# A change to a kernel

A Trainium2 kernel in Tile. Each change is traced through the code before it is run; then its result is given, and at the end why.

## The reference

~~~python
import jax, jax.numpy as jnp
from jax import lax
import numpy as np
D_MODEL = 1024
BATCH = 1
SEQ = 1024
DEPTH = 2
N_META = 16
HEAD_DIM = 64
A_Q_HEADS = D_MODEL // HEAD_DIM
A_KV_HEADS = A_Q_HEADS // 4
IDX_HEADS = 8
IDX_DIM = 64
B_HEADS = D_MODEL // HEAD_DIM
D_FF = 4 * D_MODEL
BLOCK = 128
TOPK_MAX = 256
ROPE_THETA = 10000.0
EPS = 1e-6
N_A = DEPTH // 2
N_B = DEPTH - N_A
A_Q_W = A_Q_HEADS * HEAD_DIM
A_KV_W = A_KV_HEADS * HEAD_DIM
IDX_Q_W = IDX_HEADS * IDX_DIM
A_SPLITS = (A_Q_W, A_Q_W + A_KV_W, A_Q_W + 2 * A_KV_W,
            A_Q_W + 2 * A_KV_W + IDX_Q_W, A_Q_W + 2 * A_KV_W + IDX_Q_W + IDX_DIM)
A_IN_W = A_SPLITS[-1] + IDX_HEADS
B_W = B_HEADS * HEAD_DIM
KV_IN_W = 2 * B_W + B_HEADS
kernel_name = "yoco_dsa_fox_hybrid"
def rms_norm(x, g):
    xf = x.astype(jnp.float32)
    y = xf * lax.rsqrt(jnp.mean(xf * xf, axis=-1, keepdims=True) + EPS)
    return (y * g.astype(jnp.float32)).astype(x.dtype)
def rope_tables(T, dim):
    inv = 1.0 / (ROPE_THETA ** (jnp.arange(0, dim, 2, dtype=jnp.float32) / dim))
    ang = jnp.arange(T, dtype=jnp.float32)[:, None] * inv[None, :]
    return jnp.cos(ang), jnp.sin(ang)
def rope(x, cos, sin):
    x1, x2 = jnp.split(x, 2, axis=-1)
    c = cos[None, :, None, :]
    s = sin[None, :, None, :]
    return jnp.concatenate([x1 * c - x2 * s, x1 * s + x2 * c], axis=-1).astype(x.dtype)
def sq_relu_mlp(x, w1, w2):
    h = jax.nn.relu(x @ w1)
    return (h * h) @ w2
def dsa_attention(h, w_in, q_gain, k_gain, w_out, cos, sin, topk):
    B, T, _ = h.shape
    R = A_Q_HEADS // A_KV_HEADS
    nblk = T // BLOCK
    q, k, v, qi, ki, wi = jnp.split(h @ w_in, list(A_SPLITS), axis=-1)
    q = rope(rms_norm(q.reshape(B, T, A_Q_HEADS, HEAD_DIM), q_gain), cos, sin)
    k = rope(rms_norm(k.reshape(B, T, A_KV_HEADS, HEAD_DIM), k_gain), cos, sin)
    v = v.reshape(B, T, A_KV_HEADS, HEAD_DIM)
    qi = rope(qi.reshape(B, T, IDX_HEADS, IDX_DIM), cos, sin)
    ki = rope(ki[:, :, None, :], cos, sin)[:, :, 0, :]
    wi = wi.astype(jnp.float32) * (IDX_HEADS ** -0.5 * IDX_DIM ** -0.5)
    qb = q.reshape(B, nblk, BLOCK, A_KV_HEADS, R, HEAD_DIM)
    qib = qi.reshape(B, nblk, BLOCK, IDX_HEADS, IDX_DIM)
    wib = wi.reshape(B, nblk, BLOCK, IDX_HEADS)
    key_pos = jnp.arange(T)
    scale = HEAD_DIM ** -0.5
    def per_seq(args):
        qb_s, qib_s, wib_s, k_s, v_s, ki_s = args
        def per_block(bargs):
            blk, q_blk, qi_blk, w_blk = bargs
            qpos = blk * BLOCK + jnp.arange(BLOCK)
            causal = key_pos[None, :] <= qpos[:, None]
            logits = jnp.einsum('qhd,sd->qhs', qi_blk, ki_s,
                                preferred_element_type=jnp.float32)
            score = jnp.einsum('qh,qhs->qs', w_blk, jax.nn.relu(logits))
            score = jnp.where(causal, score, -jnp.inf)
            _, idx = lax.top_k(score, topk)
            valid = idx <= qpos[:, None]
            k_sel = k_s[idx]
            v_sel = v_s[idx]
            s = jnp.einsum('qgrd,qkgd->qgrk', q_blk, k_sel,
                           preferred_element_type=jnp.float32) * scale
            s = jnp.where(valid[:, None, None, :], s, -jnp.inf)
            p = jax.nn.softmax(s, axis=-1).astype(v_s.dtype)
            return jnp.einsum('qgrk,qkgd->qgrd', p, v_sel)
        return lax.map(per_block, (jnp.arange(nblk), qb_s, qib_s, wib_s))
    o = lax.map(per_seq, (qb, qib, wib, k, v, ki))
    return o.reshape(B, T, A_Q_W) @ w_out
def shared_kv(h, w_kv, f_bias, k_gain):
    B, T, _ = h.shape
    k, v, fl = jnp.split(h @ w_kv, [B_W, 2 * B_W], axis=-1)
    k = rms_norm(k.reshape(B, T, B_HEADS, HEAD_DIM), k_gain)
    v = v.reshape(B, T, B_HEADS, HEAD_DIM)
    log_f = jax.nn.log_sigmoid(fl.astype(jnp.float32) + f_bias.astype(jnp.float32))
    c = jnp.cumsum(log_f, axis=1).transpose(0, 2, 1)
    return k, v, c
def fox_attention(h, w_q, q_gain, w_out, k, v, c):
    B, T, _ = h.shape
    q = rms_norm((h @ w_q).reshape(B, T, B_HEADS, HEAD_DIM), q_gain)
    scale = HEAD_DIM ** -0.5
    outs = []
    for blk in range(T // BLOCK):
        q0, q1 = blk * BLOCK, (blk + 1) * BLOCK
        s = jnp.einsum('bqhd,bshd->bhqs', q[:, q0:q1], k[:, :q1],
                       preferred_element_type=jnp.float32) * scale
        decay = c[:, :, q0:q1, None] - c[:, :, None, :q1]
        causal = jnp.arange(q0, q1)[:, None] >= jnp.arange(q1)[None, :]
        s = jnp.where(causal, s + decay, -jnp.inf)
        p = jax.nn.softmax(s, axis=-1).astype(v.dtype)
        outs.append(jnp.einsum('bhqs,bshd->bqhd', p, v[:, :q1]))
    o = jnp.concatenate(outs, axis=1)
    return o.reshape(B, T, B_W) @ w_out
def setup_inputs(seed: int = 0) -> dict:
    key = jax.random.key(seed)
    ks = jax.random.split(key, 18)
    def dense(k, shape, fan_in, scale=1.0):
        return jax.random.normal(k, shape, jnp.float32) * (scale * fan_in ** -0.5)
    def gain(k, shape):
        return 1.0 + 0.02 * jax.random.normal(k, shape, jnp.float32)
    kv_kv = dense(ks[11], (D_MODEL, 2 * B_W), D_MODEL)
    kv_f = dense(ks[17], (D_MODEL, B_HEADS), D_MODEL, 0.25)
    return {
        "x": jax.random.normal(ks[0], (BATCH, SEQ, D_MODEL), jnp.float32),
        "meta_tokens": jax.random.normal(ks[1], (N_META, D_MODEL), jnp.float32),
        "attn_norm": gain(ks[2], (DEPTH, D_MODEL)),
        "mlp_norm": gain(ks[3], (DEPTH, D_MODEL)),
        "mlp_w1": dense(ks[4], (DEPTH, D_MODEL, D_FF), D_MODEL),
        "mlp_w2": dense(ks[5], (DEPTH, D_FF, D_MODEL), D_FF),
        "a_w_in": dense(ks[6], (N_A, D_MODEL, A_IN_W), D_MODEL),
        "a_q_gain": gain(ks[7], (N_A, HEAD_DIM)),
        "a_k_gain": gain(ks[8], (N_A, HEAD_DIM)),
        "a_w_out": dense(ks[9], (N_A, A_Q_W, D_MODEL), A_Q_W),
        "kv_norm": gain(ks[10], (D_MODEL,)),
        "kv_w": jnp.concatenate([kv_kv, kv_f], axis=1),
        "kv_f_bias": jax.random.uniform(ks[12], (B_HEADS,), jnp.float32, 1.0, 4.0),
        "kv_k_gain": gain(ks[13], (HEAD_DIM,)),
        "b_w_q": dense(ks[14], (N_B, D_MODEL, B_W), D_MODEL),
        "b_q_gain": gain(ks[15], (N_B, HEAD_DIM)),
        "b_w_out": dense(ks[16], (N_B, B_W, D_MODEL), B_W),
    }
def reference(x, meta_tokens, attn_norm, mlp_norm, mlp_w1, mlp_w2,
              a_w_in, a_q_gain, a_k_gain, a_w_out,
              kv_norm, kv_w, kv_f_bias, kv_k_gain,
              b_w_q, b_q_gain, b_w_out):
    B, S, D = x.shape
    T = S + N_META
    Tp = -(-T // BLOCK) * BLOCK
    meta = jnp.broadcast_to(meta_tokens.astype(x.dtype)[None], (B, N_META, D))
    h = jnp.concatenate([meta, x], axis=1)
    h = jnp.pad(h, ((0, 0), (0, Tp - T), (0, 0)))
    cos, sin = rope_tables(Tp, HEAD_DIM)
    topk = min(TOPK_MAX, S // 4)
    shared = None
    for i in range(DEPTH):
        hn = rms_norm(h, attn_norm[i])
        if i < N_A:
            h = h + dsa_attention(hn, a_w_in[i], a_q_gain[i], a_k_gain[i], a_w_out[i],
                                  cos, sin, topk)
        else:
            if i == N_A:
                shared = shared_kv(rms_norm(h, kv_norm), kv_w, kv_f_bias, kv_k_gain)
            j = i - N_A
            h = h + fox_attention(hn, b_w_q[j], b_q_gain[j], b_w_out[j],
                                  shared[0], shared[1], shared[2])
        h = h + sq_relu_mlp(rms_norm(h, mlp_norm[i]), mlp_w1[i], mlp_w2[i])
    return h[:, N_META:N_META + S]
_drawn_inputs = setup_inputs
def setup_inputs(seed=0):
    import zlib
    import numpy as np
    out = dict(_drawn_inputs(seed))
    spreads = {}
    factors = {'attn_norm': 3.578,
     'a_q_gain': 8.0,
     'a_k_gain': 8.0,
     'kv_norm': 8.0,
     'kv_k_gain': 8.0,
     'b_q_gain': 8.0}
    for name, (base, spread) in spreads.items():
        noise = np.random.default_rng([zlib.crc32(name.encode()), seed]).standard_normal(out[name].shape)
        drawn = base * np.exp(spread * noise) if base else spread * noise
        out[name] = __import__('jax').numpy.asarray(drawn.astype(out[name].dtype))
    for name, factor in factors.items():
        out[name] = (out[name] * factor).astype(out[name].dtype)
    return out
~~~

## The kernel

This version passes the check below. Parts that the changes do not touch are left out, as marked.

~~~python
import math
from contextlib import ExitStack
from itertools import islice
import concourse.bass as bass
import concourse.tile as tile
from concourse import mybir
from concourse.masks import make_identity
from concourse._compat import with_exitstack
F32 = mybir.dt.float32
F32R = mybir.dt.float32r
I32 = mybir.dt.int32
AF = mybir.ActivationFunctionType
OP = mybir.AluOpType
PSUM = bass.MemoryType.PSUM
P = 128
D = 1024
NK = D // P
SEQ = 1024
NMETA = 16
T = SEQ + NMETA
NB = SEQ // P
NW = NB + 1
HD = 64
AH = 16
AG = 4
# ... lines 26 to 32 left out
QW, KW = 1024, 256
CH_A = ((0, 348), (348, 346), (694, 346))
CH_Q = ((NMETA, 342), (NMETA + 342, 342), (NMETA + 684, 340))
CH_B = ((NMETA, 512), (NMETA + 512, 512))
CH_V = ((0, NMETA + 256), (NMETA + 256, 256), (NMETA + 512, 256), (NMETA + 768, 256))
SQW = 348
LOOKB = 2
PACE = 1.0
LAGB = (6, 3)
FILLS = (5, 10, 7, 8)
BPB = (2, 2, 1, 1, 2, 2, 1, 1)
L = [NMETA + P * (b + 1) for b in range(NB)]
SC_OFF = {}
_o = 0
for _b in range(1, NB):
    SC_OFF[_b] = _o
    _o += L[_b]
SC_W = _o
# ... lines 51 to 56 stand in the diff
    size += size % 2
    out, s = [], 0
    while s < n:
        out.append((s, min(size, n - s)))
        s += size
    return out
@with_exitstack
def trunk(ctx: ExitStack, tc: tile.TileContext, x, meta_tokens, attn_norm, mlp_norm, mlp_w1, mlp_w2,
          a_w_in, a_q_gain, a_k_gain, a_w_out, kv_norm, kv_w, kv_f_bias, kv_k_gain,
          b_w_q, b_q_gain, b_w_out, rope_cos, rope_sin, out, dbg=None):
    nc = tc.nc
# ... lines 68 to 73 left out
    big = ctx.enter_context(tc.tile_pool(name="big", bufs=1))
# ... lines 75 to 94 left out
    for i, g in enumerate((a_q_gain[0], a_k_gain[0], kv_k_gain, b_q_gain[0])):
# ... lines 96 to 98 left out
    ng = cst.tile([P, 4, NK], F32, name="ng")
    for i, g in enumerate((mlp_norm[0], mlp_norm[1], kv_norm, attn_norm[1])):
# ... lines 101 to 103 left out
    def f32(ap):
        return ap.bitcast(F32)
    def split(hi, lo, src, pool=False):
        copy(hi, src)
        (nc.gpsimd if pool else nc.vector).tensor_tensor(lo, src, f32(hi), OP.subtract)
    n_w = [0]
    def w_tiles():
        n_w[0] += 1
        i = n_w[0]
        return (wp.tile([P, NK, P], F32, tag="wr", name=f"wr{i}"), wp.tile([P, NK, P], F32R, tag="wh", name=f"wh{i}"),
                wp.tile([P, NK, P], F32R, tag="wl", name=f"wl{i}"))
    def weights(w, c0, n, r0=0, gain=None, pool=False):
        raw, wh, wl = w_tiles()
        nc.sync.dma_start(raw[:, :, 0:n], w[r0:r0 + D, c0:c0 + n].rearrange("(k p) m -> p k m", p=P))
        if gain is not None:
            nc.gpsimd.tensor_tensor(raw[:, :, 0:n], raw[:, :, 0:n],
                                    gain.rearrange("p (k o) -> p k o", o=1).to_broadcast([P, NK, n]), OP.mult)
        split(wh[:, :, 0:n], wl[:, :, 0:n], raw[:, :, 0:n], pool)
        return wh, wl
    def wide_weights(w, c0, gain=None):
        out_ = []
        for half in range(2):
            raw, wh, wl = (t.rearrange("p k m -> p (k m)").rearrange("p (k m) -> p k m", k=NK // 2) for t in w_tiles())
            nc.sync.dma_start(raw, w[half * 512:half * 512 + 512, c0:c0 + 256].rearrange("(k p) m -> p k m", p=P))
            if gain is not None:
                g = gain[:, 4 * half:4 * half + 4]
                nc.gpsimd.tensor_tensor(raw, raw, g.rearrange("p (k o) -> p k o", o=1).to_broadcast([P, NK // 2, 256]),
                                        OP.mult)
            split(wh, wl, raw)
            out_.append((wh, wl))
        return out_
    def gemm(w, c0, n, xh, xl, chunks, evac, r0=0, gain=None, pool=False):
        wh, wl = weights(w, c0, n, r0, gain, pool)
        outs = [bank("pt" if n_w[0] % 2 else "ps") for _ in chunks]
        for k in range(NK):
            for j, (a, b) in enumerate(((wh, xh), (wh, xl), (wl, xh))):
                for o, (s, m) in zip(outs, chunks):
                    nc.tensor.matmul(o[0:n, 0:m], a[:, k, 0:n], b[:, k, s:s + m],
                                     start=(k == 0 and j == 0), stop=(k == NK - 1 and j == 2))
            if k == NK - 1:
                evac([(o, s, m) for o, (s, m) in zip(outs, chunks)])
            yield
    def gemm_c(w, c0, n, xh, xl, chunks, evac, gain=None, pool=False, fine=False):
        wh, wl = weights(w, c0, n, 0, gain, pool)
        post = None
        for s, m in chunks:
            o = bank()
            for k in range(NK):
                for j, (a, b) in enumerate(((wh, xh), (wh, xl), (wl, xh))):
                    nc.tensor.matmul(o[0:n, 0:m], a[:, k, 0:n], b[:, k, s:s + m],
                                     start=(k == 0 and j == 0), stop=(k == NK - 1 and j == 2))
                if fine and k in (2, 5):
# ... lines 156 to 158 left out
                    yield
# ... lines 160 to 162 left out
            yield
        if post is not None:
            post()
    def gemm_v(w, c0, xh, xl, evac, gain=None):
        ws = wide_weights(w, c0, gain)
        for t, (t0, n) in enumerate(WIN):
            o = bank()
            for half, (wh, wl) in enumerate(ws):
                for k in range(NK // 2):
                    for j, (a, b) in enumerate(((xh, wh), (xl, wh), (xh, wl))):
                        nc.tensor.matmul(o[:, 0:256], a[:, 4 * half + k, t0:t0 + P], b[:, k, :],
                                         start=(half == 0 and k == 0 and j == 0),
                                         stop=(half == 1 and k == NK // 2 - 1 and j == 2))
            evac(t, n, o)
            yield
    def weave(*gs):
        live = [[g[0], g[1], 0, g[2] if len(g) > 2 else 1.0] for g in gs]
        while live:
            x = min(live, key=lambda q: (q[2] + 0.5) / q[1] * q[3])
            if next(x[0], "end") == "end":
                live.remove(x)
            x[2] += 1
    def run(g):
        for _ in g:
            pass
    def pump(g, n):
        for _ in range(n):
            if next(g, "end") == "end":
                return False
        return True
    def chain(*gs):
        for g in gs:
            yield from g
    def alternate(a, b):
        live = True
        while live:
            live = False
            for g in (a, b):
                if next(g, "end") != "end":
                    live = True
                    yield
# ... lines 204 to 247 left out
    FULL = [P, NK, T]
    s3 = big.tile([P, IH, T], F32R, tag="A", name="qis")
    scb = big.tile(FULL, F32, tag="B", name="sc")
    sc = scb.rearrange("p k t -> p (k t)")
    spare = sc[:, SC_W:]
    eqb, rank = spare[:, 0:T], spare[:, T:2 * T]
    wi = spare[0:IH, T:2 * T]
    ajunk = spare[:, 2 * T:2 * T + L[6] // 2].bitcast(mybir.dt.bfloat16)
    sqa = spare[:, 2 * T + L[6] // 2:3 * T + L[6] // 2]
    bias0 = sqa
    def scs(b):
        return sc[:, SC_OFF[b]:SC_OFF[b] + L[b]]
    att_in = tc.alloc_tile_pool(name="att_in", bufs=1, reuse_waits="tile")
    tri = att_in.tile([P, P], F32, name="tri")
# ... lines 262 to 264 left out
    va = att_in.tile([P, NW, AG, P], F32R, name="va")
    ka = att_in.tile([P, AG // 2, T], F32, name="ka")
    s8 = att_in.tile([P, 3, NW * AH], F32, name="s8")
# ... lines 268 to 272 left out
    with tc.tile_pool(name="p0", bufs=6) as p0:
        gB = p0.tile([P, D], F32, name="gB", bufs=1)
        for t, (t0, n) in enumerate(WIN):
# ... lines 276 to 289 left out
            for c in range(2):
# ... lines 291 to 294 left out
                split(xh[:, 4 * c:4 * c + 4, t0:t0 + n], xl[:, 4 * c:4 * c + 4, t0:t0 + n], pt[:, :, 0:n])
    w_in = a_w_in[0]
    with tc.tile_pool(name="inw", bufs=2, reuse_waits="tile") as iw:
        rc = iw.tile([P, T], F32, name="rc", bufs=1)
        rs = iw.tile([P, T], F32, name="rs", bufs=1)
        nc.sync.dma_start(rc, rope_cos)
        nc.sync.dma_start(rs, rope_sin)
        def rope(src, dst, rows, name):
            rot = iw.tile([P, T], F32, tag="rot", name=f"rot{name}", bufs=1)
# ... lines 304 to 309 left out
        trifar = iw.tile([P, P], F32, name="trifar", bufs=1)
# ... lines 311 to 313 left out
        kih = iw.tile([P, T], F32R, name="kih", bufs=1)
        kil = iw.tile([P, T], F32R, name="kil", bufs=1)
        wsg = iw.tile([P, NB, IH], F32, name="wsg", bufs=1)
        wab = iw.tile([P, NB, IH], F32, name="wab", bufs=1)
        raws = {}
        def raw_tile(name, s):
            if s == 0:
                raws[name] = iw.tile([P, T], F32, tag="raw", name=f"raw_{name}")
# ... lines 322 to 324 left out
        def ki_evac(o, s, m):
# ... lines 326 to 331 left out
            split(kih[0:HD], kil[0:HD], raw[0:HD])
# ... lines 333 to 335 left out
            for b in range(1, NB):
                t0 = NMETA + P * b
                nc.tensor.transpose(wt[:, b * IH:b * IH + IH], wi[:, t0:t0 + P], ident[0:IH, 0:IH])
            wv = wt[:, IH:NB * IH].rearrange("p (b h) -> p b h", h=IH)
# ... lines 340 to 355 left out
        def k_evac(mi):
            def evac(o, s, m):
                raw = raw_tile(f"k{mi}", s)
                rest = head_norm(iw, o, s, m, G_AK, raw, sqa[:, s:], 1)
                def post():
                    rest()
                    if ends(s):
                        rope(raw, ka[:, mi], P, f"k{mi}")
                return post
            return evac
        def v_evac(t, n, o):
            split(va[0:n, t, :, 0:HD], va[0:n, t, :, HD:P], o[0:n, 0:KW].rearrange("p (g d) -> p g d", d=HD))
        rqb, qas = [], []
        def q_evac(mi):
            def evac(o, s, m):
                raw = raw_tile(f"q{mi}", s)
                nc.scalar.activation(sqa[:, s:s + m], o[:, 0:m], AF.Square)
                copy(raw[:, s:s + m], o[:, 0:m], G_AQ)
                if not ends(s):
                    return
                for t, (t0, n) in enumerate(WIN):
                    nc.tensor.matmul(rqb[0][:, t * AH + 2 * mi:t * AH + 2 * mi + 2], sqa[:, t0:t0 + P], sel2,
                                     start=True, stop=True)
                if mi == 0:
                    qas.append(big.tile(FULL, F32, tag="A", name="qa"))
                rope(raw, qas[0][:, mi], P, f"q{mi}")
            return evac
        def scores(b):
            sb = scs(b)
            t0 = NMETA + P * b
            for h in range(IH):
                for s, m in chunks_of(L[b]):
                    o = bank()
                    nc.tensor.matmul(o[:, 0:m], s3[:, h, t0:t0 + P], kih[:, s:s + m], start=True, stop=False)
                    nc.tensor.matmul(o[:, 0:m], s3[:, h, t0:t0 + P], kil[:, s:s + m], start=False, stop=True)
                    tm = iw.tile([P, 456], F32, tag="tm", name=f"tm{b}_{h}_{s}", bufs=2)
                    nc.scalar.activation(tm[:, 0:m], o[:, 0:m], AF.Relu, scale=wab[:, b, h:h + 1])
                    if h == 0:
                        nc.vector.tensor_scalar(sb[:, s:s + m], tm[:, 0:m], wsg[:, b, h:h + 1], None, OP.mult)
                    else:
                        nc.vector.scalar_tensor_tensor(sb[:, s:s + m], tm[:, 0:m], wsg[:, b, h:h + 1],
                                                       sb[:, s:s + m], OP.mult, OP.add)
# ... lines 398 to 409 stand in the diff
            nc.vector.tensor_scalar(eqb[:, 0:L[b]], scs(b), th, None, op, OP.add, accum_out=dst[:, b:b + 1])
        def threshold(b0, b1):
            bs = slice(b0, b1)
            on_act = [b for b in range(b0, b1) if b in ACT_SET]
            on_dve = [b for b in range(b0, b1) if b not in ACT_SET]
            for b in range(b0, b1):
                count(b, cnt[:, 0], 0.0, OP.is_ge)
            nc.vector.tensor_scalar(dlt[:, bs], cnt[:, 0, bs], float(TOPK), -1.0, OP.is_lt, OP.mult)
            nc.vector.tensor_scalar(cand[:, 0, bs], dlt[:, bs], 1 << 30, None, OP.bitwise_xor)
            nc.vector.tensor_scalar(one[:, bs], dlt[:, bs], 2.0, 1.0, OP.mult, OP.add)
            yield
            cur = 0
            for bit in range(30, -1, -1):
                nxt = (1 << (bit - 1)) if bit else 0
                cf = cand[:, cur].bitcast(F32)
                for b in on_act:
                    nc.scalar.activation(ajunk[:, 0:L[b]], scs(b), AF.Sign, bias=cf[:, b:b + 1], scale=-1.0,
                                         accum_out=cnt[:, cur, b:b + 1])
                nc.vector.tensor_scalar(flip[:, bs], cand[:, cur, bs], nxt, None, OP.bitwise_xor)
                for b in on_dve:
                    count(b, cnt[:, cur], cf[:, b:b + 1], OP.is_lt)
                nc.vector.tensor_tensor(dlt[:, bs], cnt[:, cur, bs], lim[:, bs], OP.is_gt)
                nc.vector.scalar_tensor_tensor(cand[:, 1 - cur, bs], dlt[:, bs], bit, flip[:, bs],
                                               OP.logical_shift_left, OP.bitwise_xor)
                cur = 1 - cur
                yield
            up = cand[:, 1 - cur]
            nc.vector.tensor_tensor(up[:, bs], cand[:, cur, bs], one[:, bs], OP.add)
            for b in range(b0, b1):
                count(b, cnt[:, 0], up.bitcast(F32)[:, b:b + 1], OP.is_ge)
            nc.vector.tensor_scalar(dlt[:, bs], cnt[:, 0, bs], float(TOPK), None, OP.is_ge)
            nc.vector.tensor_tensor(one[:, bs], one[:, bs], dlt[:, bs], OP.mult)
            nc.vector.tensor_tensor(cand[:, cur, bs], cand[:, cur, bs], one[:, bs], OP.add)
            th = cand[:, cur].bitcast(F32)
            yield
            for b in range(b0, b1):
                mask(b, th)
                yield
        def mask(b, th):
            sb = scs(b)
            n = L[b]
            t = th[:, b:b + 1]
            count(b, cnt[:, 0], t, OP.is_gt)
            nc.vector.tensor_scalar(eqb[:, 0:n], sb, t, None, OP.is_equal)
            nc.vector.tensor_tensor_scan(rank[:, 0:n], eqb[:, 0:n], eqb[:, 0:n], 0.0, OP.add, OP.max)
            nc.vector.tensor_scalar(cnt[:, 1, b:b + 1], cnt[:, 0, b:b + 1], -1.0, float(TOPK), OP.mult, OP.add)
            nc.vector.scalar_tensor_tensor(eqb[:, 0:n], rank[:, 0:n], cnt[:, 1, b:b + 1], eqb[:, 0:n],
                                           OP.is_le, OP.mult)
            nc.vector.scalar_tensor_tensor(rank[:, 0:n], sb, t, eqb[:, 0:n], OP.is_gt, OP.add)
            nc.gpsimd.tensor_scalar(sb, rank[:, 0:n], -NEG, NEG, OP.mult, OP.add)
            nc.gpsimd.tensor_tensor(sb[:, n - P:], sb[:, n - P:], tri, OP.add)
        def a_gemm(c0, n, evac):
            return gemm_c(w_in, c0, n, xh, xl, CH_A, evac, pool=True)
        run(a_gemm(QW + 2 * KW + 512, HD + IH, ki_evac))
        for mi in range(IH // 2):
            run(a_gemm(QW + 2 * KW + mi * P, P, qi_evac(mi)))
        run(chain(*[a_gemm(QW + mi * P, P, k_evac(mi)) for mi in range(2)]))
        weave((chain(*[scores(b) for b in range(1, 5)]), 16), (gemm_v(w_in, QW + KW, xh, xl, v_evac), 9))
        rqb.append(bank())
        thr = threshold(1, 5)
        weave((chain(*[scores(b) for b in range(5, NB)]), 12),
# ... lines 471 to 477 stand in the diff
        rsqrt_small(rv, ry, ry2)
        nc.vector.tensor_scalar(rv, ry, HD ** -0.5, None, OP.mult)
        nc.vector.tensor_scalar(ry2, ry, -(HD ** -0.5), None, OP.mult)
        sp8, sn8 = rv, ry2
        nc.vector.memset(bias0[:, 0:NMETA], 0.0)
        nc.vector.tensor_copy(bias0[:, NMETA:L[0]], tri)
    xp.release()
    if "qa" in dbg:
        nc.sync.dma_start(dbg["qa"], qa)
        nc.sync.dma_start(dbg["ka"], ka)
# ... lines 488 to 501 stand in the diff
            nc.gpsimd.tensor_tensor(qs[0:HD, 1::2], qb[HD:P], f32(qs[HD:P, 1::2]), OP.subtract)
            return qs
        def pv_out(po, g, t0, n, name):
            pov = po[:, 0:4 * n].rearrange("p (i e q) -> p i e q", i=2, e=2)
            for c0, e in ((0, 0), (HD, 1)):
                dst = qa[c0:c0 + HD, 2 * g:2 * g + 2, t0:t0 + n]
# ... lines 508 to 519 stand in the diff
            p3 = pm[:, 0:AH * M].rearrange("p (h s) -> p h s", s=M)
            o3 = o[0:M, 0:AH * M].rearrange("p (h s) -> p h s", s=M)
            st = aw.tile([M, 2, AH], F32, name="stm", bufs=1)
            tb = tri[0:M, 0:M].rearrange("p (o s) -> p o s", o=1).to_broadcast([M, AH, M])
            def bc(a):
                return a.rearrange("p (h o) -> p h o", o=1).to_broadcast([M, AH, M])
            nc.vector.tensor_tensor(p3, o3, bc(sp8[0:M, 0:AH]), OP.mult)
            nc.vector.tensor_tensor(p3, p3, tb, OP.add)
            nc.vector.reduce_max(st[:, 0], p3, axis=mybir.AxisListType.X)
            nc.vector.tensor_tensor(p3, p3, bc(st[:, 0]), OP.subtract)
            nc.scalar.activation(p3, p3, AF.Exp)
# ... lines 531 to 541 stand in the diff
                    nc.tensor.matmul(po[:, 0:4 * M], va[0:M, 0, g, :], th[:, v, 4 * g * M:4 * g * M + 4 * M],
# ... lines 543 to 549 stand in the diff
            bias = bias0 if b == 0 else scs(b)
            cs = chunks_of(n)
            mx = aw.tile([P, 4, 4], F32, tag="mx", name=f"mx{b}_{g}")
            nm = aw.tile([P, 4, 4], F32, tag="nm", name=f"nm{b}_{g}", bufs=3)
# ... lines 554 to 560 stand in the diff
                    o = bank()
                    for v in range(2):
                        nc.tensor.matmul(o[:, 0:m], qs[:, h, :], ks[:, g, v, s:s + m], start=(v == 0), stop=(v == 1))
                    dst = nm[:, 0, j:j + 1] if ci == len(cs) - 1 else mx[:, j, ci:ci + 1]
                    nc.vector.tensor_tensor_reduce(pj[:, s:s + m], o[:, 0:m], bias[:, s:s + m], 1.0,
                                                   2.0 * NEG if ci == 0 else mx[:, j, ci - 1:ci], OP.add, OP.max, dst)
                    yield
                if j % 2:
                    pair = slice(j - 1, j + 1)
                    nc.vector.tensor_tensor(nm[:, 1, pair], nm[:, 0, pair], sn8[:, w + j - 1:w + j + 1], OP.mult)
                    for i in (j - 1, j):
                        nc.scalar.activation(pr[i][:, 0:n], pr[i][:, 0:n], AF.Exp, bias=nm[:, 1, i:i + 1],
                                             scale=sp8[:, w + i:w + i + 1], accum_out=nm[:, 2, i:i + 1])
                    nc.vector.reciprocal(nm[:, 3, pair], nm[:, 2, pair])
                    for i in (j - 1, j):
                        nc.gpsimd.tensor_scalar(pr[i][:, 0:n], pr[i][:, 0:n], nm[:, 3, i:i + 1], 0.0, OP.mult, OP.add)
                    yield
        LOOK = 2
        def pv_stream(units):
            steps = [(b, g, pr, kb) for b, g, pr in units for kb in range(b + 2)]
            ths = {}
            def front(i):
                b, g, pr, kb = steps[i]
                rows = NMETA if kb == 0 else P
                c0 = 0 if kb == 0 else NMETA + P * (kb - 1)
                pt = bank("pt")
                for j in range(4):
                    nc.tensor.transpose(pt[:, j * P:j * P + P], pr[j][:, c0:c0 + P], ident)
                th = aw.tile([P, 2, 512], F32R, tag="th", name=f"th{b}_{g}_{kb}", bufs=3)
                split(th[0:rows, 0], th[0:rows, 1], pt[0:rows])
                ths[i] = th
            for i in range(LOOK):
                front(i)
            for i, (b, g, pr, kb) in enumerate(steps):
                if i + LOOK < len(steps):
                    front(i + LOOK)
                if kb == 0:
                    po = bank("po")
                rows = NMETA if kb == 0 else P
                th = ths.pop(i)
                for v in range(2):
                    nc.tensor.matmul(po, va[0:rows, kb, g, :], th[0:rows, v], start=(kb == 0 and v == 0),
                                     stop=(kb == b + 1 and v == 1))
# ... lines 604 to 621 stand in the diff
        nc.sync.dma_start(dbg["att"], qa)
    ep = tc.alloc_tile_pool(name="ep", bufs=1, reuse_waits="tile")
    def feed(h, mi, gain, s0, xh, xl, acc, name):
        sl = h[:, mi, s0:]
        if gain is None:
            split(xh[:, mi, s0:], xl[:, mi, s0:], sl)
        else:
            g = gain[:, mi:mi + 1]
            copy(xh[:, mi, s0:], sl, g)
            nc.vector.scalar_tensor_tensor(xl[:, mi, s0:], sl, g, f32(xh[:, mi, s0:]), OP.mult, OP.subtract)
        if mi == 0:
            nc.scalar.activation(acc[:, s0:], sl, AF.Square)
        else:
            sq = ep.tile([P, T], F32, tag="sq", name=f"fsq{name}{mi}")
# ... lines 636 to 642 left out
    def project_out(att, w, h, chunks, s0, xh, xl, acc, gain, resid, name):
        with tc.tile_pool(name=f"op{name}", bufs=1, reuse_waits="tile") as op:
            ah = op.tile(FULL, F32R, name=f"ah{name}")
            al = op.tile(FULL, F32R, name=f"al{name}")
            for k in range(NK):
                split(ah[:, k, s0:], al[:, k, s0:], att[:, k, s0:])
# ... lines 649 to 656 left out
            run(chain(*[gemm(w, mi * P, P, ah, al, chunks, out_evac(mi)) for mi in range(NK)]))
    def x_transposed(op):
        for t, (t0, n) in enumerate(WIN):
            xt = op.tile([P, D], F32, tag="xt2", name=f"xt2{t}", bufs=3)
            nc.sync.dma_start(xt[0:n], x_rows(t))
            for c in range(2):
# ... lines 663 to 666 left out
                copy(ht[:, 4 * c:4 * c + 4, t0:t0 + n], pt[:, :, 0:n])
# ... lines 668 to 670 left out
    acc = ep.tile([P, T], F32, tag="acc", name="acc0")
    project_out(qa, a_w_out[0], ht, CH_A, 0, xh, xl, acc, ng[:, 0], x_transposed, "a")
    if "h1" in dbg:
        nc.sync.dma_start(dbg["h1"], ht)
    def mlp(h, layer, chunks, s0, xh, xl, acc, after):
        w1, w2 = mlp_w1[layer], mlp_w2[layer]
        with tc.tile_pool(name=f"mlp{layer}", bufs=2, reuse_waits="tile") as mp:
# ... lines 678 to 680 left out
            r2 = mp.tile([P, T], F32, name=f"r2{layer}", bufs=1)
            for s, m in chunks:
                nc.vector.reciprocal(r2[:, s:s + m], acc[:, s:s + m])
            acc2 = ep.tile([P, T], F32, tag="acc", name=f"acc{layer + 1}") if layer == 0 else None
            def up_evac(c, mi):
                def evac(outs):
                    for o, s, m in outs:
# ... lines 688 to 690 left out
                        split(rh[:, mi, s:s + m], rl[:, mi, s:s + m], r[:, 0:m])
# ... lines 692 to 703 left out
            for c in range(FF // D):
                run(chain(*[gemm(w1, c * D + mi * P, P, xh, xl, chunks, up_evac(c, mi)) for mi in range(NK)]))
                for mi in range(NK):
# ... lines 707 to 710 left out
                    run(g)
            if layer:
                after(mp, NK - 1, None)
# ... lines 714 to 724 left out
    hsp = tc.dram_tile([P, NK, T], F32, name="hsp")
    nc.sync.dma_start(hsp, ht)
    cdr = tc.dram_tile([AH, T], F32, name="cdr")
    G_KV, G_ATT = ng[:, 2], ng[:, 3]
    with tc.tile_pool(name="bw", bufs=2, reuse_waits="tile") as bw:
        mean_square(vb_, CH_A)
        rt = bw.tile([P, 3, NW], F32, name="rt", bufs=1)
        for c in range(3):
            pt = bank().rearrange("p (j q) -> p j q", j=4)
            for j in range(3):
                t0, n = WIN[3 * c + j]
                nc.tensor.transpose(pt[:, j, :], vb_[:, t0:t0 + P], ident)
# ... lines 737 to 740 left out
        cq = bw.tile([P, NB, AH], F32, name="cq", bufs=1)
        sqb = ep.tile([P, T], F32, tag="sq", name="sqb")
        def f_evac(outs):
            z = bw.tile([P, T], F32, tag="kr", name="z")
            c8 = bw.tile([P, T], F32, tag="kr", name="c8")
# ... lines 746 to 760 left out
            for b in range(NB):
                t0 = NMETA + P * b
                nc.tensor.transpose(ct[:, b * AH:b * AH + AH], cc[:, t0:t0 + P], ident[F0:F1, F0:F1])
            copy(cq, ct[:, 0:NB * AH].rearrange("p (b h) -> p b h", h=AH), -1.0)
# ... lines 765 to 769 left out
        def bk_evac(mi):
            def evac(o, s, m):
                if s == 0:
                    kr[mi] = bw.tile([P, T], F32, tag="kr", name=f"kr{mi}")
# ... lines 774 to 784 left out
        def v_rest(t, raw, s, m):
                pt = bank().rearrange("p (j q) -> p j q", j=4)
                ws = [(w, t0, n) for w, (t0, n) in enumerate(WIN) if s <= t0 < s + m]
                for j, (w, t0, n) in enumerate(ws):
                    nc.tensor.transpose(pt[0:n, j, :], raw[:, t0 - s:t0 - s + n], ident)
                for j, (w, t0, n) in enumerate(ws):
# ... lines 791 to 794 left out
        qb_ = big.tile(FULL, F32, tag="B", name="qb")
# ... lines 796 to 805 left out
        def qkv(t):
            return chain(q_gemm(t), k_gemm(t), v_gemm(t))
        run(gemm(kv_w, 2 * D + AH - F1, F1, xh, xl, CH_A, f_evac, gain=G_KV))
        run(qkv(0))
        if "qb" in dbg:
            nc.sync.dma_start(dbg["qb"], qb_[:, :, NMETA:])
            nc.sync.dma_start(dbg["cdr"], cdr)
        K0 = L[3]
        def stage_0(h):
            t = h // 2
            a0, a1 = HD * (h % 2), HD * (h % 2) + HD
            o0, o1 = HD - a0, P - a0
            ks = bw.tile([P, 2, K0], F32R, tag="bk0", name=f"bk0{h}")
            split(ks[a0:a1, 0], ks[a0:a1, 1], kr[t][a0:a1, 0:K0])
            nc.sync.dma_start(f32(ks[o0:o1]), f32(ks[a0:a1]))
            cb = bw.tile([P, T], F32, tag="bcb", name=f"bcb{h}", bufs=1)
            nc.sync.dma_start(cb, cdr[h:h + 1, :].to_broadcast([P, T]))
            return ks, cb, stage_q(h, 0)
        def stage_1(h):
            t = h // 2
            a0, a1 = HD * (h % 2), HD * (h % 2) + HD
            o0, o1 = HD - a0, P - a0
            ks = bw.tile([P, 2, 512], F32R, tag="bk1", name=f"bk1{h}", bufs=1)
            split(ks[a0:a1, 0], ks[a0:a1, 1], kr[t][a0:a1, K0:])
            nc.sync.dma_start(f32(ks[o0:o1]), f32(ks[a0:a1]))
            return ks, stage_q(h, 1)
        def stage_q(h, half):
            a0, a1 = HD * (h % 2), HD * (h % 2) + HD
            o0, o1 = HD - a0, P - a0
            qs = bw.tile([P, 512], F32R, tag=f"bq{half}", name=f"bq{h}_{half}", bufs=1)
            q = qb_[a0:a1, h // 2, NMETA + 512 * half:NMETA + 512 * half + 512]
            copy(qs[a0:a1], q)
            nc.vector.tensor_tensor(qs[o0:o1], q, f32(qs[a0:a1]), OP.subtract)
            return qs
        def fox_unit(h, half, st, pr):
# ... lines 841 to 843 left out
            qs = st[half][-1]
            for j in range(4):
                b = 4 * half + j
                n = L[b]
                pj = bw.tile([P, n], F32, tag=f"bp{b}", name=f"bp{b}_{h}", bufs=BPB[b])
                pr.append(pj)
                nc.gpsimd.tensor_scalar(pj, cb[:, 0:n], 1.0, cq[:, b, h:h + 1], OP.mult, OP.add)
                nc.gpsimd.affine_select(out=pj[:, n - P:], in_=pj[:, n - P:], pattern=[[-1, P]], compare_op=OP.is_ge,
                                        fill=NEG, base=0, channel_multiplier=1)
                cs = [(0, L[0] + 128 * b)] if b < 3 else [(0, K0 // 2), (K0 // 2, K0 // 2)]
                if half:
                    cs.append((K0, n - K0))
                for ci, (s, m) in enumerate(cs):
                    o = bank()
                    ks = st[s >= K0][0]
                    ko = s - K0 if s >= K0 else s
                    for v in range(2):
                        nc.tensor.matmul(o[:, 0:m], qs[:, j * P:j * P + P], ks[:, v, ko:ko + m],
                                         start=(v == 0), stop=(v == 1))
                    dst = nm[:, 0, j:j + 1] if ci == len(cs) - 1 else mx[:, j, ci:ci + 1]
                    nc.vector.tensor_tensor_reduce(pj[:, s:s + m], o[:, 0:m], pj[:, s:s + m], 1.0,
                                                   2.0 * NEG if ci == 0 else mx[:, j, ci - 1:ci], OP.add, OP.max, dst)
                    yield
                if j % 2:
                    pair = slice(j - 1, j + 1)
                    nc.vector.tensor_scalar(nm[:, 1, pair], nm[:, 0, pair], -(HD ** -0.5), None, OP.mult)
                    for i in (j - 1, j):
                        nc.scalar.activation(pr[i], pr[i], AF.Exp, bias=nm[:, 1, i:i + 1], scale=HD ** -0.5,
                                             accum_out=nm[:, 2, i:i + 1])
                    nc.vector.reciprocal(nm[:, 3, pair], nm[:, 2, pair])
                    for i in (j - 1, j):
                        nc.gpsimd.tensor_scalar(pr[i], pr[i], nm[:, 3, i:i + 1], 0.0, OP.mult, OP.add)
                    yield
        def fox_stream(units):
            steps = [(h, half, pr, kb) for h, half, pr in units for kb in range(4 * half + 5)]
            ths = {}
            def front(i):
                h, half, pr, kb = steps[i]
                rows = NMETA if kb == 0 else P
                c0 = 0 if kb == 0 else NMETA + P * (kb - 1)
                j0 = max(0, kb - 1 - 4 * half)
                pt = bank("pt")
                for j in range(j0, 4):
                    nc.tensor.transpose(pt[:, j * P:j * P + P], pr[j][:, c0:c0 + P], ident)
                th = bw.tile([P, 2, 512], F32R, tag="bth", name=f"bth{h}_{half}_{kb}", bufs=LOOKB + 1)
                split(th[0:rows, 0, j0 * P:], th[0:rows, 1, j0 * P:], pt[0:rows, j0 * P:])
# ... lines 890 to 892 left out
            for i, (h, half, pr, kb) in enumerate(steps):
# ... lines 894 to 902 left out
                if kb == last:
                    a0, a1 = HD * (h % 2), HD * (h % 2) + HD
                    c0 = NMETA + 512 * half
# ... lines 906 to 908 left out
                yield
        units = [(h, half, []) for h in range(AH) for half in range(2)]
        pvs = fox_stream(units)
# ... lines 912 to 914 left out
        for u, (h, half, pr) in enumerate(units):
            t = h // 2
            if half == 0:
                st[h].append(stage_1(h))
            elif h + 1 < AH:
                st[h + 1] = [stage_0(h + 1)]
            if half == 0 and h % 2 == 0:
                if u:
                    run(fill)
                fill = qkv(t + 1) if t + 1 < NK else iter(())
            todo = [(fox_unit(h, half, st[h], pr), (6, 13)[half])]
            if u:
# ... lines 927 to 929 left out
                todo.append((islice(pvs, n), n, PACE))
            n = FILLS[u % 4]
            todo.append((islice(fill, n), n))
            weave(*todo)
        run(pvs)
    if "attb" in dbg:
        nc.sync.dma_start(dbg["attb"], qb_[:, :, NMETA:])
    h2 = big.tile(FULL, F32, tag="A", name="h2")
    nc.sync.dma_start(h2[:, :, NMETA:], hsp[:, :, NMETA:])
    xl = ep.tile(FULL, F32R, tag="xl", name="xl1")
    acc = ep.tile([P, T], F32, tag="acc", name="acc9")
    xh = big.tile(FULL, F32R, tag="B", name="xh1")
    project_out(qb_, b_w_out[0], h2, CH_B, NMETA, xh, xl, acc, ng[:, 1], None, "o")
    def to_out(mp, mi, _):
        ot = mp.tile([P, NB, P], F32, tag="ot", name=f"ot{mi}")
        for half in range(2):
            pt = bank()
            for j in range(4):
                t0 = NMETA + P * (4 * half + j)
# ... lines 949 to 955 left out
_OUT = (1, 1024, 1024)
# ... lines 957 to 966 left out
def kernel(**inputs):
# ... lines 968 to 976 left out
    for name, a in named:
        arrays[f"in_{name}_dram"] = a
        args.append(nc.dram_tensor(f"in_{name}_dram", a.shape, _mybir.dt.from_np(a.dtype), kind="ExternalInput").ap())
    args.append(nc.dram_tensor("out_0_dram", _OUT, _mybir.dt.float32, kind="ExternalOutput").ap())
# ... lines 981 to 984 left out
~~~

## The check

Each version is built for the chip and then run in the instruction-level simulator with its race detector on. The run must end, and the outputs must be finite and agree with the reference within bounds. A version can fail by a data race, a semaphore race, a deadlock, NaN or inf, wrong values, a read of memory that it has not written, or a refusal by the build. The simulator fills memory that was never written with NaN and refuses most reads of bytes that still belong to an earlier tile. Tile gives a tile its slot at its first write; tiles of one tag take their slots in the order in which the code first writes them, while other ready work may be reordered; a deadlock over slots is found when the kernel is built.

## Change 1, to the kernel above

~~~diff
--- before.py
+++ after.py
@@ -51,6 +51,8 @@
 WIN = [(0, NMETA)] + [(NMETA + P * b, P) for b in range(NB)]
 ACT_SET = (2, 3, 5, 6)
 LAG = 2
+THR_Q = 16
+THR_A = (1, 1, 1, 1, 1)
 def chunks_of(n):
     parts = -(-n // 512)
     size = -(-n // parts)
@@ -398,12 +400,12 @@
                 if h % 2:
                     yield
             nc.vector.tensor_tensor(sb[:, L[b] - P:], sb[:, L[b] - P:], trifar, OP.add)
-        cand = iw.tile([P, 2, NB], I32, name="cand", bufs=1)
-        flip = iw.tile([P, NB], I32, name="flip", bufs=1)
-        cnt = iw.tile([P, 2, NB], F32, name="cnt", bufs=1)
-        dlt = iw.tile([P, NB], I32, name="dlt", bufs=1)
-        one = iw.tile([P, NB], I32, name="one", bufs=1)
-        lim = iw.tile([P, NB], F32, name="lim", bufs=1)
+        cand = att_in.tile([P, 2, NB], I32, name="cand")
+        flip = att_in.tile([P, NB], I32, name="flip", bufs=1)
+        cnt = att_in.tile([P, 2, NB], F32, name="cnt", bufs=1)
+        dlt = att_in.tile([P, NB], I32, name="dlt", bufs=1)
+        one = att_in.tile([P, NB], I32, name="one", bufs=1)
+        lim = att_in.tile([P, NB], F32, name="lim", bufs=1)
         for b in range(1, NB):
             nc.vector.memset(lim[:, b:b + 1], float(L[b] - 2 * TOPK + 1 if b in ACT_SET else L[b] - TOPK))
         def count(b, dst, th, op):
@@ -471,7 +473,8 @@
               (chain(*[a_gemm(mi * P, P, q_evac(mi)) for mi in range(2)]), 6), (thr, 37))
         if "sc" in dbg:
             nc.sync.dma_start(dbg["sc"], sc[:, 0:SC_W])
-        weave((threshold(5, NB), 36), (chain(*[a_gemm(mi * P, P, q_evac(mi)) for mi in range(2, QW // P)]), 18))
+        thr = threshold(5, NB)
+        weave((islice(thr, THR_Q), THR_Q), (chain(*[a_gemm(mi * P, P, q_evac(mi)) for mi in range(2, QW // P)]), 18))
         qa = qas[0]
         rv, ry, ry2 = (s8[:, i] for i in range(3))
         nc.vector.tensor_scalar(rv, rqb[0][:, 0:NW * AH], EPS, None, OP.add)
@@ -488,14 +491,15 @@
         nc.sync.dma_start(dbg["bias"], sc[:, 0:SC_W])
     with tc.tile_pool(name="atw", bufs=2, reuse_waits="tile") as aw:
         ks = aw.tile([P, AG, 2, T], F32R, name="ks", bufs=1)
-        for g in range(AG):
-            p0_, p1_ = HD * (g % 2), HD * (g % 2) + HD
-            o0, o1 = HD - p0_, P - p0_
-            split(ks[p0_:p1_, g, 0], ks[p0_:p1_, g, 1], ka[p0_:p1_, g // 2])
-            nc.sync.dma_start(f32(ks[o0:o1, g]), f32(ks[p0_:p1_, g]))
-        def q_stack(t0, name):
-            qs = aw.tile([P, AH, P], F32R, tag="qs", name=f"qs{name}")
-            qb = qa[:, :, t0:t0 + P]
+        for i, (s, e) in enumerate(((0, L[1]), (L[1], L[4]), (L[4], T))):
+            for g in range(AG):
+                p0_, p1_ = HD * (g % 2), HD * (g % 2) + HD
+                o0, o1 = HD - p0_, P - p0_
+                split(ks[p0_:p1_, g, 0, s:e], ks[p0_:p1_, g, 1, s:e], ka[p0_:p1_, g // 2, s:e], pool=i > 0)
+                nc.sync.dma_start(f32(ks[o0:o1, g, :, s:e]), f32(ks[p0_:p1_, g, :, s:e]))
+        def q_stack(t0, n, name):
+            qs = aw.tile([P, AH, n], F32R, tag=f"qs{n}", name=f"qs{name}", bufs=2 if n == P else 1)
+            qb = qa[:, :, t0:t0 + n]
             copy(qs[0:HD, 0::2], qb[0:HD])
             copy(qs[HD:P, 1::2], qb[HD:P])
             nc.gpsimd.tensor_tensor(qs[HD:P, 0::2], qb[0:HD], f32(qs[0:HD, 0::2]), OP.subtract)
@@ -508,12 +512,12 @@
                 copy(dst, pov[HD - c0:P - c0, :, e])
                 nc.vector.tensor_tensor(dst, dst, pov[c0:c0 + HD, :, e], OP.add)
         def meta_block():
-            qs = q_stack(0, "m")
+            qs = q_stack(0, NMETA, "m")
             o = bank()
             M = NMETA
             for h in range(AH):
                 for v in range(2):
-                    nc.tensor.matmul(o[:, h * M:h * M + M], qs[:, h, :], ks[:, h // 4, v, 0:M],
+                    nc.tensor.matmul(o[0:M, h * M:h * M + M], qs[:, h, :], ks[:, h // 4, v, 0:M],
                                      start=(v == 0), stop=(v == 1))
             pm = aw.tile([M, AH * M + P], F32, name="pm", bufs=1)
             nc.vector.memset(pm, 0.0)
@@ -531,11 +535,13 @@
             nc.vector.reduce_sum(st[:, 1], p3, axis=mybir.AxisListType.X)
             nc.vector.reciprocal(st[:, 1], st[:, 1])
             nc.vector.tensor_tensor(p3, p3, bc(st[:, 1]), OP.mult)
+            yield
             pt = bank()
             for h in range(AH):
                 nc.tensor.transpose(pt[:, h * M:h * M + M], pm[:, h * M:h * M + P], ident[0:M, 0:M])
             th = aw.tile([M, 2, AH * M], F32R, name="thm", bufs=1)
             split(th[:, 0], th[:, 1], pt[0:M, 0:AH * M])
+            yield
             for g in range(AG):
                 po = bank()
                 for v in range(2):
@@ -543,7 +549,7 @@
                                      start=(v == 0), stop=(v == 1))
                 pv_out(po, g, 0, M, f"m{g}")
         pbuf = [aw.tile([P, T], F32, name=f"pb{i}", bufs=1) for i in range(8)]
-        pbuf += [spare[:, i * T:i * T + T] for i in range(2)] + [ka[:, i] for i in range(2)]
+        pbuf += [ka[:, i] for i in range(2)] + [spare[:, i * T:i * T + T] for i in range(2)]
         n_p = [0]
         def unit(b, g, qs, pr):
             n = L[b]
@@ -554,7 +560,7 @@
             w = (b + 1) * AH + 4 * g
             for j in range(4):
                 h = 4 * g + j
-                pj = pbuf[n_p[0] % len(pbuf)]
+                pj = pbuf[n_p[0] % (len(pbuf) if b > 4 else 10)]
                 n_p[0] += 1
                 pr.append(pj)
                 for ci, (s, m) in enumerate(cs):
@@ -604,18 +610,25 @@
                 if kb == b + 1:
                     pv_out(po, g, NMETA + P * b, P, f"{b}_{g}")
                 yield
-        meta_block()
+        meta = meta_block()
         units = [(b, g, []) for b in range(NB) for g in range(AG)]
         pvs = pv_stream(units)
-        n_s = {}
+        qs = {0: q_stack(NMETA, P, "0")}
         for u, (b, g, pr) in enumerate(units):
-            if g == 0:
-                qs = q_stack(NMETA + P * b, str(b))
-            if u < LAG:
-                run(unit(b, g, qs, pr))
-            else:
-                bp = units[u - LAG][0]
-                weave((unit(b, g, qs, pr), 4 * len(chunks_of(L[b])) + 2), (islice(pvs, bp + 2), bp + 2))
+            if g == 1 and b + 1 < NB:
+                qs[b + 1] = q_stack(NMETA + P * (b + 1), P, str(b + 1))
+            todo = [(unit(b, g, qs[b], pr), 4 * len(chunks_of(L[b])) + 2)]
+            if u >= LAG:
+                n = units[u - LAG][0] + 2
+                todo.append((islice(pvs, n), n))
+            if b < 5:
+                n = min(THR_A[b], 36)
+                todo.append((islice(thr, n), n))
+            weave(*todo)
+            if u == 20 - 1:
+                run(thr)
+            if u in (5, 6, 7):
+                next(meta, None)
         run(pvs)
     att_in.release()
     if "att" in dbg:
~~~

### Trace

1. The diff, in order.
- Constants `THR_Q = 16` and `THR_A` are added.
- `cand`, `flip`, `cnt`, `dlt`, `one`, `lim` move from `iw` to `att_in`.
- `threshold(5, NB)` is kept as `thr`, with only 16 of its steps woven with the q GEMMs.
- `ks` is built in three column ranges, the later two with `pool=True`.
- `q_stack` takes a width `n` and a tag `qs{n}`.
- `meta_block` uses `o[0:M, ...]` and becomes a generator with two yields.
- `pbuf` is reordered: pb0..pb7, ka0, ka1, spare0, spare1.
- The index in `unit` becomes `n_p[0] % (len(pbuf) if b > 4 else 10)`.
- The attention loop weaves unit, PV stream and `thr`, runs `thr` out at u = 19, and advances `meta` at u = 5, 6, 7.

2. Does the suspended threshold use anything that dies with `inw`? It reads `scs(b)`, `eqb`, `rank` and `ajunk`, all in `scb` of `big`, and `tri` plus the six small tiles, all in `att_in`. `trifar`, `wab` and `wsg` belong to `scores`, whose weave has ended. `att_in` is released after `run(pvs)`. The small tiles are a few hundred bytes in all. Closed.

3. Are all threshold steps issued before b = 5 reads its mask? The yields are 1 + 31 + 1 + 3 = 36. Sixteen come from `THR_Q`, and units u = 0..19 (b = 0..4) give one each, so the total is 36. Mask 7 executes in step 36, and `run(thr)` at u = 19 ends the generator. Unit 20, the first with b = 5, is traced later and reads `scs(5)` after its mask. Closed.

4. Does the scratch collide? `eqb` and `rank` are `spare[:, 0:2080]`. `ajunk` is `spare[:, 2080:2536]`, since L[6] = 912, and `bias0` starts at 2536. `bias0` is written after the q weave, its last reader of `sqa` done. Spare0 and spare1 are pbuf entries 10 and 11, outside the modulus 10 used for b ≤ 4. The larger modulus begins after `thr` ends. That reordering does its work.

5. `ks` pieces: L[1] = 272, L[4] = 656, T = 1040. The ranges 0:272, 272:656, 656:1040 cover all columns for every g. Each DMA fills the opposite 64 partitions from the half just split. The GpSimd subtraction has SBUF operands only. All splits are traced before ka0 or ka1 is reused as pbuf 8 or 9. Closed.

6. Meta block: `qs16` is [P, 16, 16], so the matmul stationary operand has 16 columns and the output has 16 rows, matching `o[0:M]`. `q_stack(0, ...)` is traced at u = 5. PV writes for other blocks start at column 16 and do not touch columns 0:16. The three `next` calls run all three segments, and the third writes `qa[..., 0:16]`. `pm` and `thm` persist at bufs=1. The final read of `qa` comes afterwards.

7. Query stacks: at g = 1 of block b, `qs[b+1]` is created under `qs128` with two slots. It displaces `qs[b-1]`, whose last use is unit (b-1, 3), already traced. PV for block b+1 has not overwritten its own `qa` columns yet, so the input is intact. Closed.

8. Do ten probability buffers suffice while three units are in play? For b ≤ 4, unit u writes indices 4u..4u+3 mod 10. Unit u-2 holds 4u-8..4u-5, that is 4u+2..4u+5. So heads j = 2, 3 of unit u take the buffers of heads 0, 1 of unit u-2, and the weave order decides.
- u = 2 (b = 0): unit total 6, PV total 2. j0 goes at 0.083 and j1 at 0.25 (tie, unit first). The PV step at 0.25 issues fronts 0, 1, 2. j2 goes at 0.583, after unit 0's reads.
- b = 3, bp = 3: the last front of u-2 is at step 2, 2.5/5 = 0.5. j2 starts at 5.5/10 = 0.55. Safe.
- b = 4, bp = 4: the last front is at step 3, 3.5/6 = 0.583, while j2's first chunk goes at 0.55. That chunk writes columns 0:328. The pending front kb = 5 reads 528:656. Front kb = 4 was at 0.417. The second chunk, 328:656, goes at 0.65, after the read. Safe by columns.

9. Does the change of modulus from 10 to 12 keep live buffers apart? Twenty units with b ≤ 4 consume `n_p` 0..79.
- Unit 18 (b = 4, g = 2): 72..75 mod 10 = 2, 3, 4, 5.
- Unit 19 (b = 4, g = 3): 76..79 mod 10 = 6, 7, 8, 9.
- Unit 20 (b = 5, g = 0): 80..83 mod 12 = 8, 9, 10, 11.

Unit 20's j = 0 and j = 1 therefore take pbuf[8] and pbuf[9], which hold unit 19's heads j = 2 and 3.

10. Has unit 19 been consumed by then? With `LAG = 2`, weave 20 issues `units[18][0] + 2` = 6 PV steps, those of unit 18. `LOOK = 2` lets steps 4 and 5 issue unit 19's fronts kb = 0 and 1, at 4.5/6 = 0.75 and 0.917. Unit 20 has total 10: j0 chunks go at 0.05 and 0.15, j1 chunks at 0.25 and 0.35, the exp and normalise pair at 0.45. All of them precede every front of unit 19. The fronts kb = 2..5 come in weave 21. Nothing copied the old probabilities: `pr` holds the view itself, `pr.append(pj)`.

11. Is this a race or a wrong value? Tile orders accesses to a buffer in the order the code issues them, so the overwrite and later transposes are synchronised. Unit 19's PV reads block 5's probabilities of heads 0 and 1 for heads 14 and 15 of block 4. Those 784 columns are written and finite, and the transposes stop at column 656. With PV on group 3's values, `qa` rows 528..655 receive another query block's distribution for two heads, normally far from right with gains scaled by 8.

12. After the switch, units 21 and 22 take 0..3 and 4..7, and unit 23 takes 8..11. Unit 22's clash with unit 19's 6, 7 follows unit 19's PV reads in weave 21. The fault is confined to that boundary but is met on every schedule. No build, space or deadlock fault shows in the printed lines, and the body of `bank` is left out. The forecast is finite, wrong attention output for block 4, carried through the rest of the network into the result.

Verdict before the run: it gives wrong values (chance of passing: 4 in 100).

### Result

The version gave wrong values.

~~~text
output 0 (1, 1024, 1024): relative error 4.705e-01 (under 2e-2 is asked for); farthest at (0, 513, 244): -38.63418960571289 for 11.45784854888916
~~~

## Trying a fix

Steps 9 and 10 found this fault: unit 20 claims pbuf[8] and pbuf[9] too early. Output row 513 is column 529 of qa, inside block 4's 528..655. The repair must start the twelve-buffer cycle at index 10, which follows unit 19's 9.

~~~diff
--- before.py
+++ after.py
@@ -561,5 +561,5 @@
             for j in range(4):
                 h = 4 * g + j
-                pj = pbuf[n_p[0] % (len(pbuf) if b > 4 else 10)]
+                pj = pbuf[(n_p[0] + 2) % len(pbuf) if b > 4 else n_p[0] % 10]
                 n_p[0] += 1
                 pr.append(pj)
~~~

Unit 20 now takes 82..85 mod 12, that is 10, 11, 0, 1. Unit 21 takes 2..5 after unit 18's fronts in weave 20, and unit 22 takes 6..9 after unit 19's in weave 21. Spare0 and spare1 are entered after run(thr). No space or tile is added. The ten-buffer phase is untouched and its weave order holds when recounted; what remains is a second value fault hidden under block 4's error, which looks unlikely. Chance of passing: 93 in 100.

The patched version passed the check.

The run confirms that starting the twelve-buffer cycle at index 10 removes the wrong values; it was not run on a chip. The patch cures the fault: units 19 and 20 now hold disjoint buffers, and it adds no wait between them. It gives up no part of the change. The ten-buffer phase still rests on weave order and columns, and the pass tests that only for this weave. The word "must" in the try is too strong: index 10 is one start that keeps unit 20 off unit 19's 6..9. What is needed is that no slot is rewritten before the last transpose that reads its old columns.

## Why change 1 failed

The rule that decides the case comes from the code: `pr.append(pj)` keeps a view, so a probability buffer must outlive its last transpose in `pv_stream`, which lags two units behind. Before the change one modulus of 12 held for all units, so each unit reused the buffers of the unit three before, already read. Tile's ordering keeps the wrong program order, so a chip would compute the same wrong weights.

The trace in hindsight. The forecast was right, and steps 9 and 10 decided it; both recount. Step 8's near misses hold as well: 0.5 before 0.55, and for b = 4 the columns 0:328 against 528:656. The patched version keeps that phase as it was and passed. Step 11's claim that the values are "normally far from right" was an expectation, which the measured error settled. Step 12 left the body of `bank` aside, and nothing in the verdict rests on it.

To carry over. When a rotating buffer index changes its modulus partway, list the slots of the last units before the switch and the first after it, and compare them with the lagging reader's position in the weave. Checking each modulus alone misses the overlap.
